# A change to a kernel

A Trainium2 kernel in Tile. Each change is traced through the code before it is run; then its result is given, and at the end why.

## The inputs

From the reference program:

~~~python
D_MODEL = 1024
BATCH = 1
SEQ = 1024
DEPTH = 1
GRID_W = 64
FN_GROUPS = 4
FN_GROUP_DIM = 64
FN_WIDTH = FN_GROUPS * FN_GROUP_DIM
NA_HEADS = 8
NA_HEAD_DIM = 64
NA_WIDTH = NA_HEADS * NA_HEAD_DIM
NA_KR_MAX = 8
NA_KC = 16
NA_QC = 16
NA_KCB = 2 * NA_KC
NA_NCB = GRID_W // NA_QC
NEG_INF = -1e30
SSM_GROUPS = 16
SSM_GROUP_DIM = 16
SSM_WIDTH = SSM_GROUPS * SSM_GROUP_DIM
SSM_STATE = 64
DT_MIN = 1e-3
DT_MAX = 1e-1
N_BRANCH = 3
D_FF = 4 * D_MODEL
D_IN = FN_WIDTH + 3 * NA_WIDTH + SSM_WIDTH + N_BRANCH * D_MODEL
RMS_EPS = 1e-6
kernel_name = 'hybrid_fnet_natten_s5_encoder'
_drawn_inputs = setup_inputs
def setup_inputs(seed: int = 0) -> dict:
    key = jax.random.key(seed)
    ks = jax.random.split(key, 24)
    L = DEPTH
    def nrm(i, shape, scale):
        return scale * jax.random.normal(ks[i], shape, jnp.float32)
    n_idx = jnp.arange(SSM_STATE, dtype=jnp.float32)
    shp_a = (L, 2, SSM_GROUPS, SSM_STATE)
    return {
        'x': nrm(0, (BATCH, SEQ, D_MODEL), 1.0),
        'g_mix': 1.0 + nrm(1, (L, D_MODEL), 0.01),
        'w_in': nrm(2, (L, D_MODEL, D_IN), D_MODEL ** -0.5),
        'na_rpb': nrm(3, (L, NA_HEADS, 2 * NA_KR_MAX - 1, 2 * NA_KC - 1), 0.02),
        'ssm_a_re': -0.5 + nrm(4, shp_a, 0.01),
        'ssm_a_im': math.pi * n_idx + nrm(5, shp_a, 0.01),
        'ssm_log_dt': jax.random.uniform(ks[6], (L, 2, SSM_GROUPS), jnp.float32,
                                         math.log(DT_MIN), math.log(DT_MAX)),
        'ssm_b_re': nrm(7, (L, 2, SSM_GROUPS, SSM_STATE, SSM_GROUP_DIM), (2 * SSM_GROUP_DIM) ** -0.5),
        'ssm_b_im': nrm(8, (L, 2, SSM_GROUPS, SSM_STATE, SSM_GROUP_DIM), (2 * SSM_GROUP_DIM) ** -0.5),
        'ssm_c_re': nrm(9, (L, 2, SSM_GROUPS, SSM_GROUP_DIM, SSM_STATE), 2 ** -0.5),
        'ssm_c_im': nrm(10, (L, 2, SSM_GROUPS, SSM_GROUP_DIM, SSM_STATE), 2 ** -0.5),
        'ssm_d': nrm(11, (L, SSM_WIDTH), 1.0),
        'w_glu': nrm(12, (L, SSM_WIDTH, SSM_WIDTH), SSM_WIDTH ** -0.5),
        'w_br_fn': nrm(13, (L, FN_WIDTH, D_MODEL), FN_WIDTH ** -0.5),
        'w_br_na': nrm(14, (L, NA_WIDTH, D_MODEL), NA_WIDTH ** -0.5),
        'w_br_ssm': nrm(15, (L, SSM_WIDTH, D_MODEL), SSM_WIDTH ** -0.5),
        'w_out': nrm(16, (L, D_MODEL, D_MODEL), D_MODEL ** -0.5),
        'g_ffn': 1.0 + nrm(17, (L, D_MODEL), 0.01),
        'w_up': nrm(18, (L, D_MODEL, D_FF), D_MODEL ** -0.5),
        'w_down': nrm(19, (L, D_FF, D_MODEL), D_FF ** -0.5),
        'g_final': 1.0 + nrm(20, (D_MODEL,), 0.01),
    }
def setup_inputs(seed=0):
    import zlib
    import numpy as np
    out = dict(_drawn_inputs(seed))
    spreads = {}
    factors = {'g_mix': 8.0, 'na_rpb': 29.078, 'ssm_a_re': 64.0, 'g_ffn': 33.291, 'g_final': 35.121}
    for name, (base, spread) in spreads.items():
        noise = np.random.default_rng([zlib.crc32(name.encode()), seed]).standard_normal(out[name].shape)
        drawn = base * np.exp(spread * noise) if base else spread * noise
        out[name] = __import__('jax').numpy.asarray(drawn.astype(out[name].dtype))
    for name, factor in factors.items():
        out[name] = (out[name] * factor).astype(out[name].dtype)
    return out
~~~

## The kernel

This version passes the check below. Parts that the changes do not touch are left out, as marked.

~~~python
import math
from contextlib import ExitStack
import numpy as np
import concourse.bass as bass
import concourse.tile as tile
from concourse import mybir
from concourse._compat import with_exitstack
F32 = mybir.dt.float32
F32R = mybir.dt.float32r
I32 = mybir.dt.int32
AF = mybir.ActivationFunctionType
ALU = mybir.AluOpType
P = 128
D = 1024
N = 1024
W = 64
H2 = 512
EPS = 1e-6
TC = 8
NK = 128
MAGIC = 12582912.0
LOG2E = 1.4426950408889634
LN2_HI = 0.693145751953125
LN2_LO = 1.42860682030941723212e-6
TWO_PI = 2.0 * math.pi
# ... lines 26 to 28 left out
EXP_C = [1.0 / math.factorial(i) for i in range(9)]
SIN_T = float(np.nextafter(np.float32(TWO_PI), np.float32(0)))
CS = (0, 8, 24, 32)
JT = (0, 1, 1, 2)
class Side:
    def __init__(self, gen, rate):
        self.gen = gen
        self.rate = rate
        self.credit = 0.0
        self.done = False
    def step(self):
        if not self.done:
            try:
                next(self.gen)
            except StopIteration:
                self.done = True
    def tick(self):
        self.credit += self.rate
        while self.credit >= 1.0 and not self.done:
            self.credit -= 1.0
            self.step()
    def finish(self):
        while not self.done:
            self.step()
class Trunk:
    def __init__(self, ctx, tc, aps):
# ... lines 55 to 57 left out
        self.sp = ctx.enter_context(tc.tile_pool(name="sp", bufs=36))
        self.wp = ctx.enter_context(tc.tile_pool(name="wp", bufs=4))
        self.mp = ctx.enter_context(tc.tile_pool(name="mp", bufs=21))
        self.cp = ctx.enter_context(tc.tile_pool(name="cp", bufs=1))
        self.tp = ctx.enter_context(tc.tile_pool(name="tp", bufs=1))
        self.pp = ctx.enter_context(tc.tile_pool(name="pp", bufs=8, space=bass.MemoryType.PSUM))
# ... lines 64 to 69 left out
        self.u_scr = self.nc.dram_tensor("u_scr", (256, 1024), F32, kind="Internal").ap()
        self.b_scr = self.nc.dram_tensor("b_scr", (8, 2, P, 1024), F32, kind="Internal").ap()
        self.y_scr = self.nc.dram_tensor("y_scr", (2, 8, 16, 8, 128), F32, kind="Internal").ap()
        self.t_scr = self.nc.dram_tensor("t_scr", (3, 8, P, 1024), F32, kind="Internal").ap()
        self.x_scr = self.nc.dram_tensor("x_scr", (8, P, 1024), F32, kind="Internal").ap()
        self.h_scr = self.nc.dram_tensor("h_scr", (16, 7, P, 512), F32, kind="Internal").ap()
        self.v_scr = self.nc.dram_tensor("v_scr", (4, W, 8, 4, P), F32, kind="Internal").ap()
    def name(self, s):
        self.n += 1
        return f"{s}_{self.n}"
    def s(self, shape, dt=F32, nm="s"):
        return self.sp.tile(shape, dt, tag="s", name=self.name(nm))
    def m(self, shape, dt=F32, nm="m"):
        return self.mp.tile(shape, dt, tag="m", name=self.name(nm))
    def c(self, shape, dt=F32, nm="c"):
        nm = self.name(nm)
        return self.cp.tile(shape, dt, tag=nm, name=nm)
    def tiny(self, shape, dt=F32, nm="t", bufs=4):
        return self.tp.tile(shape, dt, tag=nm, name=self.name(nm), bufs=bufs)
    def ps(self, shape):
        return self.pp.tile(shape, F32, tag="ps", name=self.name("ps"))
    def dma(self, out, in_):
        return self.nc.sync.dma_start(out=out, in_=in_)
    def tick(self):
        for s in list(self.sides):
            s.tick()
            if s.done:
                self.sides.remove(s)
    def side(self, gen, rate):
        s = Side(gen, rate)
        self.sides.append(s)
        return s
    def w_raw(self, i):
        if i >= len(self.wq) or i in self.wraw or i in self.wsplit:
            return
        src, shape = self.wq[i]
        t = self.wp.tile(shape, F32, tag="w", name=self.name("wr"))
        self.dma(t, src)
        self.wraw[i] = t
    def w_cut(self, i):
        if i >= len(self.wq) or i in self.wsplit:
            return
        self.w_raw(i)
        r = self.wraw.pop(i)
        shape = self.wq[i][1]
        big = shape[1] * shape[2] > 512
        hi = self.s(shape, F32R, "wh") if big else self.m(shape, F32R, "wh")
        lo = self.s(shape, F32R, "wl") if big else self.m(shape, F32R, "wl")
        self.nc.scalar.copy(hi, r)
        self.nc.vector.tensor_tensor(out=lo, in0=r, in1=hi.bitcast(F32), op=ALU.subtract)
        self.wsplit[i] = (hi, lo)
    def w_next(self, count=1, ahead=1, far=2):
        i = self.wpos
        self.wpos += count
        for j in range(i, i + count):
            self.w_cut(j)
        got = [self.wsplit.pop(j) for j in range(i, i + count)]
        self.w_ahead(ahead, far)
        return got
    def w_ahead(self, cut, raw):
        for j in range(self.wpos, self.wpos + raw):
            self.w_raw(j)
        for j in range(self.wpos, self.wpos + cut):
            self.w_cut(j)
    def mm(self, out, pairs, start=True, stop=True, more=False):
        last = len(pairs) - 1
        for i, (l, r) in enumerate(pairs):
            self.nc.tensor.matmul(out=out, lhsT=l, rhs=r, start=start and i == 0, stop=stop and i == last,
                                  skip_group_check=more)
    def mm_main(self, out, pairs, every=3):
        last = len(pairs) - 1
        for i, (l, r) in enumerate(pairs):
            self.nc.tensor.matmul(out=out, lhsT=l, rhs=r, start=i == 0, stop=i == last)
            if i % every == every - 1:
                self.tick()
    @staticmethod
    def three(lh, ll, rh, rl):
        return [(lh, rh), (lh, rl), (ll, rh)]
    def proj(self, w, act, half, blocks=False):
        wh, wl = w
        ps = self.ps([P, H2])
        pairs = []
        for k in range(8):
            rh, rl = (t[:, k % 2, :] for t in act[half][k // 2])
            if blocks:
                rh, rl = (t.rearrange("p (r j c) -> p j r c", j=4, c=16) for t in (rh, rl))
            pairs += self.three(wh[:, k, :], wl[:, k, :], rh, rl)
        self.mm_main(ps, pairs)
        return ps
    def split(self, hi, lo, src, scale=None):
        nc = self.nc
        if scale is None:
            nc.scalar.copy(hi, src)
            nc.vector.tensor_tensor(out=lo, in0=src, in1=hi.bitcast(F32), op=ALU.subtract)
        else:
            nc.scalar.mul(hi, src, scale)
            nc.vector.scalar_tensor_tensor(out=lo, in0=src, scalar=scale, in1=hi.bitcast(F32), op0=ALU.mult, op1=ALU.subtract)
    def rstd(self, ss):
        V = self.nc.vector
        y, h, t = (self.tiny([P, 1], F32, x, 4) for x in ("ry", "rh", "rt"))
        V.tensor_scalar(out=h, in0=ss, scalar1=-0.5 / D, scalar2=-0.5 * EPS, op0=ALU.mult, op1=ALU.add)
        V.tensor_scalar(out=y.bitcast(I32), in0=h.bitcast(I32), scalar1=-0.5, scalar2=519526879.0, op0=ALU.mult, op1=ALU.add)
        for _ in range(3):
            V.scalar_tensor_tensor(out=t, in0=y, scalar=h, in1=y, op0=ALU.mult, op1=ALU.mult)
            V.scalar_tensor_tensor(out=y, in0=t, scalar=1.5, in1=y, op0=ALU.add, op1=ALU.mult)
        return y
    def norm_a(self, x, h=None):
        q = self.s([P, D], F32, "h") if h is None else h
        ss = self.tiny([P, 1], F32, "ss", 4)
        self.nc.scalar.activation(q, x, AF.Square, accum_out=ss)
        h = x if h is None else h
        self.nc.vector.tensor_scalar_mul(h, x, self.rstd(ss))
        return h
    def norm_b(self, hs, act, half, k, g):
        ps = self.ps([P, H2])
        for j in range(4):
            self.nc.tensor.transpose(ps[:, P * j:P * j + P], hs[j][:, k * P:(k + 1) * P], self.ident)
        hi, lo = act[half][k // 2]
        self.split(hi[:, k % 2, :], lo[:, k % 2, :], ps, g[:, k:k + 1])
    def act_tiles(self, half, nm):
        return [(self.s([P, 2, H2], F32R, nm + "h"), self.s([P, 2, H2], F32R, nm + "l")) for _ in range(4)]
    def cmul(self, o, a, b, ta, tb, ea, eb, conj_b=False):
        M, S, A = ALU.mult, (ALU.add if conj_b else ALU.subtract), (ALU.subtract if conj_b else ALU.add)
        ea.tensor_tensor(out=ta, in0=a[0], in1=b[0], op=M)
        eb.tensor_tensor(out=tb, in0=a[1], in1=b[1], op=M)
        ea.tensor_tensor(out=o[0], in0=ta, in1=tb, op=S)
        ea.tensor_tensor(out=ta, in0=a[1], in1=b[0], op=M)
        eb.tensor_tensor(out=tb, in0=a[0], in1=b[1], op=M)
        ea.tensor_tensor(out=o[1], in0=ta, in1=tb, op=A)
    def stt(self, out, in0, scalar, in1, op0, op1, t):
        G = self.nc.gpsimd
        G.tensor_scalar(out=t, in0=in0, scalar1=scalar, scalar2=None, op0=op0)
        G.tensor_tensor(out=out, in0=t, in1=in1, op=op1)
    def exp16(self, out, x, t):
        G, V = self.nc.gpsimd, self.nc.vector
# ... lines 205 to 215 left out
    def ssm_params(self):
        nc, V, G, a = self.nc, self.nc.vector, self.nc.gpsimd, self.a
# ... lines 218 to 229 left out
        T = lambda i: pt[:, i, :]
        TT = lambda o, x, y, op: G.tensor_tensor(out=o, in0=x, in1=y, op=op)
        TS = lambda o, x, s1, s2, o1, o2: G.tensor_scalar(out=o, in0=x, scalar1=s1, scalar2=s2, op0=o1, **({} if o2 is None else {"op1": o2}))
# ... lines 233 to 327 left out
        V.tensor_tensor(out=ddiag, in0=dd.unsqueeze(2).to_broadcast([16, 16, 16]),
                        in1=self.eye16.unsqueeze(1).to_broadcast([16, 16, 16]), op=ALU.mult)
        self.ssm_dd = ddiag
        yield
    def renorm(self, c, s, t1, t2):
        V = self.nc.gpsimd
        V.tensor_tensor(out=t1, in0=c, in1=c, op=ALU.mult)
        V.tensor_tensor(out=t2, in0=s, in1=s, op=ALU.mult)
        V.tensor_tensor(out=t1, in0=t1, in1=t2, op=ALU.add)
        V.tensor_scalar(out=t1, in0=t1, scalar1=-0.5, scalar2=1.5, op0=ALU.mult, op1=ALU.add)
        V.tensor_tensor(out=c, in0=c, in1=t1, op=ALU.mult)
        V.tensor_tensor(out=s, in0=s, in1=t1, op=ALU.mult)
    def ssm_turn_a(self, q):
        V, G = self.nc.vector, self.nc.gpsimd
        sh = [P, 4, NK]
        f, n = self.m(sh, F32, "ef"), self.m(sh, F32, "en")
        tn = self.ssm_keep[:, 1, 4 * q:4 * q + 4]
        V.tensor_tensor(out=f, in0=tn.unsqueeze(2).to_broadcast(sh), in1=self.kidx.unsqueeze(1).to_broadcast(sh), op=ALU.mult)
        V.tensor_scalar(out=n, in0=f, scalar1=MAGIC, scalar2=None, op0=ALU.add)
        V.tensor_scalar(out=n, in0=n, scalar1=MAGIC, scalar2=None, op0=ALU.subtract)
        V.tensor_tensor(out=f, in0=f, in1=n, op=ALU.subtract)
        self.ssm_f.append((f, n))
    def ssm_turn_b(self, q):
        V, A = self.nc.vector, self.nc.scalar
        f, n = self.ssm_f[q]
        self.ssm_f[q] = None
        E = self.s([P, 2, 4, NK], F32, "E")
        A.activation(E[:, 1], f, AF.Sin, scale=SIN_T)
        A.activation(n, f, AF.Sin, scale=0.5 * SIN_T)
        A.activation(n, n, AF.Square)
        V.tensor_scalar(out=E[:, 0], in0=n, scalar1=-2.0, scalar2=1.0, op0=ALU.mult, op1=ALU.add)
        self.ssm_E.append(E)
    def ssm_prep(self, q):
        nc, V, G, A = self.nc, self.nc.vector, self.nc.gpsimd, self.nc.scalar
        g0 = 4 * q
        gs = slice(g0, g0 + 4)
        pa, bbar, bhat = self.ssm_pa, self.ssm_bb, self.ssm_bh
        def product(out, x, y, sh):
            t = self.m(sh, F32, "pt")
            V.tensor_tensor(out=t, in0=x[1], in1=y[1], op=ALU.mult)
            V.tensor_tensor(out=out[:, 0], in0=x[0], in1=y[0], op=ALU.mult)
            yield
            V.tensor_tensor(out=out[:, 0], in0=out[:, 0], in1=t, op=ALU.subtract)
            V.tensor_tensor(out=t, in0=x[1], in1=y[0], op=ALU.mult)
            yield
            V.tensor_tensor(out=out[:, 1], in0=x[0], in1=y[-1], op=ALU.mult)
            V.tensor_tensor(out=out[:, 1], in0=out[:, 1], in1=t, op=ALU.subtract if len(y) == 3 else ALU.add)
            yield
        U = self.m([P, 4, NK], F32, "U")
        self.dma(U, self.u_scr[64 * q:64 * q + 64].rearrange("(g c) (s k) -> (c s) g k", g=4, k=NK))
        AA = self.s([P, 2, 4, 8, 16], F32, "AA")
# ... lines 379 to 381 left out
        BB = self.s([P, 2, 4, 16, 8], F32, "BB")
# ... lines 383 to 385 left out
        AA = AA.rearrange("p i g s c -> p i g (s c)")
        bz = self.m([P, 2, 4, 64], F32, "bz")
        G.memset(bz, 0.0)
        for i in range(2):
            A.copy(bz[0:64, i, :, 0:16], bbar[0:64, i, gs, :])
            A.copy(bz[64:128, i, :, 32:48], bbar[64:128, i, gs, :])
        yield
        for _ in range(6 if q == 0 else 0):
            yield
        BT = self.s([P, 4, 2, P], F32, "BT")
        for b in range(2):
            ps = self.ps([P, 2, 2, P])
            for j in range(2):
                for i in range(2):
                    nc.tensor.transpose(ps[:, j, i, :], BB[:, i, 2 * b + j].rearrange("p c s -> p (c s)"), self.ident)
            A.copy(BT[:, 2 * b:2 * b + 2], ps)
            yield
        ps = self.ps([64, 4, P])
# ... lines 404 to 407 left out
        kt = self.m([16, 4, 16], F32, "kt")
        A.copy(kp[:, :, 7:15, :], psv[0:16])
        A.copy(kp[:, :, 0:7, :], psv[32:48, :, 0:7, :])
        A.copy(kt, psv[32:48, :, 7, :])
        yield
        V.tensor_tensor(out=kt, in0=kt, in1=self.ssm_dd[:, gs, :], op=ALU.add)
        V.tensor_tensor(out=kp[:, :, 7, :], in0=kp[:, :, 7, :], in1=kt, op=ALU.add)
        yield
        M = self.m([P, 4, P], F32, "M")
# ... lines 417 to 420 left out
    def ssm_data(self, q):
        nc, V, G, A = self.nc, self.nc.vector, self.nc.gpsimd, self.nc.scalar
        AA, BT, M, U = self.ssm_mat.pop(q)
        sh = [P, 4, NK]
        E = self.ssm_E[q]
        self.ssm_E[q] = None
        L = 4 * NK
        flat = lambda t: t.rearrange("p g k -> p (g k)")
        rz = self.m(sh, F32, "rz")
        V.tensor_tensor(out=rz, in0=self.ssm_keep[:, 0, 4 * q:4 * q + 4].unsqueeze(2).to_broadcast(sh),
                        in1=self.kmask.unsqueeze(1).to_broadcast(sh), op=ALU.mult)
# ... lines 432 to 439 left out
        V.tensor_tensor(out=ta, in0=pv[0], in1=E[:, 0], op=ALU.mult)
        V.tensor_tensor(out=tb, in0=pv[1], in1=E[:, 1], op=ALU.mult)
        yield
        V.tensor_tensor(out=tc_, in0=pv[1], in1=E[:, 0], op=ALU.mult)
        V.tensor_tensor(out=td, in0=pv[0], in1=E[:, 1], op=ALU.mult)
        yield
        V.tensor_tensor(out=ta, in0=ta, in1=tb, op=ALU.add)
        V.tensor_tensor(out=tc_, in0=tc_, in1=td, op=ALU.subtract)
# ... lines 448 to 458 left out
        V.tensor_tensor(out=ta, in0=zs[0], in1=E[:, 0], op=ALU.mult)
        V.tensor_tensor(out=tb, in0=zs[1], in1=E[:, 1], op=ALU.mult)
        yield
        V.tensor_tensor(out=td, in0=zs[1], in1=E[:, 0], op=ALU.mult)
        V.tensor_tensor(out=tc_, in0=zs[0], in1=E[:, 1], op=ALU.mult)
        yield
        V.tensor_tensor(out=ta, in0=ta, in1=tb, op=ALU.subtract)
        V.tensor_tensor(out=tc_, in0=tc_, in1=td, op=ALU.add)
        yield
        yield
        ps = self.ps(sh)
# ... lines 470 to 473 left out
        Y = self.m(sh, F32, "Y")
        A.copy(Y, ps)
        yield
        self.dma(self.y_scr[q // 2, :, :, q % 2 * 4:q % 2 * 4 + 4].rearrange("s c g k -> (s c) g k"), Y)
        self.y_done += 1
    def ssm_gelu(self, hf):
        V, G, A = self.nc.vector, self.nc.gpsimd, self.nc.scalar
# ... lines 481 to 491 left out
        V.scalar_tensor_tensor(out=t1, in0=t1, scalar=1.0 / 0.044715, in1=yT, op0=ALU.add, op1=ALU.mult)
        yield
        A.activation(t1, t1, AF.Tanh, scale=0.044715 * math.sqrt(2.0 / math.pi))
        yield
        V.scalar_tensor_tensor(out=g2, in0=t1, scalar=1.0, in1=yT, op0=ALU.add, op1=ALU.mult)
        self.g2[hf] = g2
        yield
    def ssm(self):
        self.g2, self.ssm_E, self.ssm_f, self.ssm_mat = {}, [], [], {}
        yield from self.ssm_params()
        def matrices():
            for q in range(4):
                while len(self.ssm_mat) > 1:
                    yield
                yield from self.ssm_prep(q)
        def data():
            for q in range(4):
                while q not in self.ssm_mat:
                    yield
                yield from self.ssm_data(q)
        glw = []
        def after():
            for hf in range(2):
                while self.y_done < 2 * hf + 2:
                    yield
                if hf == 1:
                    glw.append(self.m([P, 2, 2, P], F32, "glw"))
                    self.dma(glw[0], self.a["w_glu"])
                yield from self.ssm_gelu(hf)
        self.y_done = 0
        gens = [data(), matrices(), after()]
        while gens:
            for g in list(gens):
                try:
                    next(g)
                except StopIteration:
                    gens.remove(g)
            yield
        nc, V, A = self.nc, self.nc.vector, self.nc.scalar
        wh, wl = self.m([P, 2, 2, P], F32R, "glh"), self.m([P, 2, 2, P], F32R, "gll")
        self.split(wh, wl, glw.pop())
        g = []
        for hf in range(2):
            gh, gl = self.s([P, 1024], F32R, "gh"), self.s([P, 1024], F32R, "gl")
            self.split(gh, gl, self.g2[hf].rearrange("p s k -> p (s k)"), 0.5)
            g.append((gh, gl))
            yield
        for _ in range(3):
            yield
        for o in range(2):
            y3 = self.s([P, NK, 8], F32, "y3")
            for half in range(2):
                ps = self.ps([P, H2])
                pairs = []
                for k in range(2):
                    sl = slice(half * H2, half * H2 + H2)
                    pairs += self.three(wh[:, o, k, :], wl[:, o, k, :], g[k][0][:, sl], g[k][1][:, sl])
                self.mm(ps, pairs)
                tg = self.m([P, 4, NK], F32, "tg")
                A.activation(tg, ps.rearrange("p (s k) -> p s k", k=NK), AF.Tanh, scale=0.5)
                yield
                s4 = slice(4 * half, 4 * half + 4)
                V.scalar_tensor_tensor(out=y3[:, :, s4].rearrange("p k s -> p s k"), in0=tg, scalar=1.0,
                                       in1=self.g2[o][:, s4, :], op0=ALU.add, op1=ALU.mult)
                yield
            yield from self.spill(o, y3.rearrange("p k s -> p (k s)"), 0.25)
        self.spilled.add("ssm")
    def spill(self, ct, y, scale=None):
        hi, lo = self.s([P, N], F32R, "sph"), self.s([P, N], F32R, "spl")
        self.split(hi, lo, y, scale)
        yield
        self.dma(self.b_scr[ct, 0], hi.bitcast(F32))
        self.dma(self.b_scr[ct, 1], lo.bitcast(F32))
        yield
    def unspill(self, ct0, kt):
        got = []
        for k in range(kt):
            row = []
            if kt == 4:
                t = [self.s([P, N], F32R, "act") for _ in range(2)]
                for i in range(2):
                    self.dma(t[i].bitcast(F32), self.b_scr[ct0 + k, i])
                row = [tuple(x[:, H2 * half:H2 * half + H2] for x in t) for half in range(2)]
            else:
                for half in range(2):
                    t = [self.m([P, H2], F32R, "act") for _ in range(2)]
                    for i in range(2):
                        self.dma(t[i].bitcast(F32), self.b_scr[ct0 + k, i, :, H2 * half:H2 * half + H2])
                    row.append(tuple(t))
            got.append(row)
        return got
    def fft(self):
        nc, V, A, G = self.nc, self.nc.vector, self.nc.scalar, self.nc.gpsimd
        ct = self.m([P, 2, 256], F32R, "ct")
        G.dma_start(out=ct, in_=self.a["dft_c"].rearrange("i p x -> p i x"))
        cols = self.tiny([P, 4, 2], F32R, "alt", 1)
        G.dma_start(out=cols, in_=self.a["dft_n"])
        Y = [self.s([P, N], F32, "yf") for _ in range(2)]
        for par in range(2):
            tab = [[self.s([P, 2, 2, 256], F32R, "pt") for _ in range(2)] for _ in range(2)]
            for i in range(2):
                for b in range(2):
                    G.dma_start(out=tab[i][b], in_=self.a["dft_p"][par, i, b])
            yield
            for u in range(2):
                zh, zl = self.zf[u][par]
                vh, vl = self.s([P, 4, 256], F32R, "vh"), self.s([P, 4, 256], F32R, "vl")
                for b in range(2):
                    ps = self.ps([P, 2, 256])
                    for i in range(2):
                        t = slice((2 * b + i) * P, (2 * b + i + 1) * P)
                        self.mm(ps[:, i, :], self.three(zh[:, t], zl[:, t], ct[:, 0, :], ct[:, 1, :]))
                    yield
                    self.split(vh[:, 2 * b:2 * b + 2, :], vl[:, 2 * b:2 * b + 2, :], ps)
                    yield
                pa, pb = self.ps([P, H2]), self.ps([P, H2])
                for ps, cs in ((pa, 0), (pb, 1)):
                    pairs = []
                    for nt in range(4):
                        c = slice(cs * P, cs * P + P)
                        th, tl = tab[0][nt // 2][:, nt % 2, cs, :], tab[1][nt // 2][:, nt % 2, cs, :]
                        pairs += self.three(vh[:, nt, c], vl[:, nt, c], th, tl)
                    self.mm(ps[:, 0:256], pairs)
                    yield
                if par == 0:
                    pairs = []
                    for nt in range(4):
                        pairs += [(vh[:, nt, 0:P], cols[:, nt, :]), (vl[:, nt, 0:P], cols[:, nt, :])]
                    self.mm(pa[:, 256:258], pairs)
                bs = self.m([P, 256], F32, "bs")
                A.copy(bs, pb[:, 0:256])
                yield
                y = Y[u]
                if par == 0:
                    V.tensor_tensor(out=y[:, 0:H2:2], in0=pa[:, 0:256], in1=bs, op=ALU.subtract)
                    V.tensor_copy(y[:, H2:H2 + 1], pa[:, 256:257])
                    V.tensor_tensor(out=y[:, H2 + 2:N:2][:, ::-1], in0=pa[:, 1:256], in1=bs[:, 1:256], op=ALU.add)
                else:
                    V.tensor_tensor(out=y[:, 1:H2:2], in0=pa[:, 0:256], in1=bs, op=ALU.subtract)
                    V.tensor_tensor(out=y[:, H2 + 1:N:2][:, ::-1], in0=pa[:, 0:256], in1=bs, op=ALU.add)
                yield
        for u in range(2):
            yield from self.spill(6 + u, Y[u])
        self.spilled.add("fn")
    def attn_in(self, ps, half, qk, is_q):
        nc, V, A = self.nc, self.nc.vector, self.nc.scalar
        sl = slice(half * H2, half * H2 + H2)
        for h in range(2):
            own, oth = slice(64 * h, 64 * h + 64), slice(64 - 64 * h, 128 - 64 * h)
            if is_q:
                t = qk["q", h]
                A.mul(t[own, sl], ps[own], 0.125)
                V.scalar_tensor_tensor(out=t[oth, sl], in0=ps[own], scalar=0.125, in1=t[own, sl].bitcast(F32),
                                       op0=ALU.mult, op1=ALU.subtract)
            else:
                t, lo = qk["k", h], qk["kl", h]
                A.copy(t[own, sl], ps[own])
                self.dma(t[oth, sl].bitcast(F32), t[own, sl].bitcast(F32))
                V.tensor_tensor(out=lo[own, sl], in0=ps[own], in1=t[own, sl].bitcast(F32), op=ALU.subtract)
                self.dma(lo[oth, sl].bitcast(F32), lo[own, sl].bitcast(F32))
    def attn_pair(self, pr, qk):
        nc, V, A, G = self.nc, self.nc.vector, self.nc.scalar, self.nc.gpsimd
        grid = lambda t: t.rearrange("p (r c) -> p r c", c=W)
        vj, bm, st = {}, {}, {}
        OT = self.s([P, N], F32, "OT")
        OTv = grid(OT)
        units = [(h, j, half) for j in range(4) for half in range(2) for h in range(2)]
        nu = len(units)
        def load_v(i):
            h, j = i % 2, i // 2
            t = self.m([P, 4, P], F32R, "vj")
            src = self.v_scr[:, CS[j]:CS[j] + 32, 2 * pr + h].rearrange("r c g x -> r c (g x)")
            G.dma_start(out=t.rearrange("p g x -> p (g x)").bitcast(F32), in_=src)
            vj[h, j] = t
        def bias(u):
            h, j, half = units[u]
            t = self.m([P, 384], F32, "bm")
            G.dma_start(out=t, in_=self.a["rpb"][2 * pr + h, half, JT[j]])
            bm[u] = t
        def scores(u):
            h, j, half = units[u]
            c0 = H2 * half + P * j
            at = (slice(None), slice(4 * half, 4 * half + 12), slice(CS[j], CS[j] + 32))
            ps = self.ps([P, H2])
            self.mm(ps[:, 0:384], [(qk["q", h][:, c0:c0 + P], grid(qk[k, h])[at]) for k in ("k", "kl")])
            sm = self.m([P, 384], F32, "sm")
            mx = self.tiny([P, 1], F32, "mx", 4)
            V.tensor_tensor_reduce(out=sm, in0=ps[:, 0:384], in1=bm.pop(u), scale=-1.0, scalar=3.0e38,
                                   op0=ALU.add, op1=ALU.min, accum_out=mx)
            st[u] = (sm, mx)
        def power(u):
            sm, mx = st[u]
            su = self.tiny([P, 1], F32, "su", 4)
            A.activation(sm, sm, AF.Exp, bias=mx, scale=-1.0, accum_out=su)
            st[u] = (sm, su)
        def weights(u):
            sm, su = st[u]
            rc = self.tiny([P, 1], F32, "rc", 4)
            V.reciprocal(rc, su)
            if u % 2:
                A.mul(sm, sm, rc)
            else:
                V.tensor_scalar_mul(sm, sm, rc)
            st[u] = sm
        def turn(u):
            h, j, half = units[u]
            sm = st.pop(u)
            ps = self.ps([P, 3, P])
            for i in range(3):
                nc.tensor.transpose(ps[:, i, :], sm[:, i * P:(i + 1) * P], self.ident)
            st["p", u] = p = self.s([P, 2, 3, P], F32R, "p")
            self.split(p[:, 0], p[:, 1], ps)
        def values(u):
            h, j, half = units[u]
            ps = self.ps([P, 2, 2, P])
            vt = vj.pop((h, j))
            for hf in range(2):
                p = st.pop(("p", u - 2 + 2 * hf))
                for i in range(3):
                    nc.tensor.matmul(out=ps[:, hf], lhsT=vt[:, i + hf, :], rhs=p[:, :, i, :],
                                     start=i == 0, stop=i == 2)
            st["o", u] = ps
        def out(u):
            h, j, half = units[u]
            ps = st.pop(("o", u))
            hs, ot = slice(64 * h, 64 * h + 64), slice(64 * (1 - h), 64 * (1 - h) + 64)
            tmp = self.m([P, 2, P], F32, "ot")
            A.copy(tmp[hs], ps[ot, :, 0])
            V.tensor_tensor(out=tmp[hs], in0=ps[hs, :, 1], in1=tmp[hs], op=ALU.add)
            V.tensor_tensor(out=OTv[hs, :, 16 * j:16 * j + 16].rearrange("p (h r) c -> p h r c", h=2),
                            in0=ps[hs, :, 0].rearrange("p h (r c) -> p h r c", c=16), in1=tmp[hs].rearrange("p h (r c) -> p h r c", c=16), op=ALU.add)
        load_v(0)
        for i in range(4):
            bias(i)
        yield
        load_v(1)
        yield
        yield
        for _ in range(4):
            yield
        for i in range(nu + 8):
            if 0 <= i - 2 < nu:
                weights(i - 2)
            if i >= 8 and units[i - 8][2] == 1:
                out(i - 8)
            if i < nu:
                scores(i)
            if 0 <= i - 4 < nu:
                turn(i - 4)
            if i < nu:
                power(i)
            if i >= 6 and i - 6 < nu and units[i - 6][2] == 1:
                values(i - 6)
            if i + 4 < nu:
                bias(i + 4)
            if i % 2 == 1 and i // 2 + 2 < 8:
                load_v(i // 2 + 2)
            yield
        yield from self.spill(2 + pr, OT)
    def consts(self):
        nc = self.nc
        k = self.c([P, 400], F32, "konst")
        self.dma(k, self.a["konst"])
        self.gs = self.c([P, 2, 8], F32, "gs")
        self.dma(self.gs, self.a["gs"])
        self.ident = k[:, 0:P]
        self.sigma = k[:, P:P + 1]
        self.eye16 = k[0:16, 0:16]
        self.kidx = k[:, 144:272]
        self.kmask = k[:, 272:400]
    def g_row(self, nm):
        t = self.s([P, D], F32, nm)
        self.nc.gpsimd.dma_start(out=t, in_=self.a[nm].partition_broadcast(P))
        return t
    def queue(self):
        a = self.a
        wi = lambda i: (a["w_in"][i], [P, 8, P])
        q = [wi(14), wi(15)]
        q += [(a["w_v"][i], [P, 2, H2]) for i in range(4)]
        for step in self.steps:
            if step[0] == "q":
                q += [wi(2 + int(step[1])), wi(6 + int(step[1]))]
            elif step == "fn":
                q += [wi(0), wi(1)]
            elif step[0] in "tg":
                bi, d = int(step[1]), int(step[2])
                nm, br, kt, _ = self.order[bi]
                if step[0] == "t" or (bi, d) not in self.early:
                    q += [wi(16 + 8 * br + d)]
                if step[0] == "t":
                    self.early.add((bi, d))
                else:
                    q += [(a["w_br_" + nm][d], [P, kt, P])]
        q += [(a["w_out"][0, i], [P, 2, H2]) for i in range(4)]
        q += [(a["w_out"][1, i // 2][:, i % 2:i % 2 + 1, :], [P, 1, H2]) for i in range(8)]
        self.wq = q
    def run(self):
        nc, V, A, G = self.nc, self.nc.vector, self.nc.scalar, self.nc.gpsimd
        self.order = (("ssm", 2, 2, 0), ("na", 1, 4, 2), ("fn", 0, 2, 6))
        self.steps = ("t10 t11 q0 t12 q1 t13 t14 q2 t15 q3 t16 t17 fn u0 g00 g01 g02 at g03 g04 g05 g06 g07 u1 "
                      "g10 g11 g12 g13 g14 g15 u2 g16 g17 g20 g21 g22 g23 g24 g25 g26 g27").split()
        self.early = set()
        self.queue()
        self.zf, self.spilled = [], set()
        xs = []
        def load_x():
            xs.append(self.s([P, D], F32, "x"))
            t = len(xs) - 1
            self.dma(xs[t], self.a["x"][t * P:(t + 1) * P, :])
        load_x()
        self.consts()
        for _ in range(3):
            load_x()
        self.w_raw(0)
        self.w_raw(1)
        for _ in range(4):
            load_x()
        hT = []
        uts = [self.s([P, 8, NK], F32, "uT") for _ in range(2)]
        for t in range(4):
            self.norm_a(xs[t])
        self.w_cut(0)
        for half in range(2):
            hT.append(self.act_tiles(half, "hT"))
            for k in range(8):
                self.norm_b(xs[4 * half:4 * half + 4], hT, half, k, self.gs[:, 0])
                if half == 0 and k == 3:
                    self.w_cut(1)
            xs[4 * half:4 * half + 4] = [None] * 4
            if half == 0:
                ws = self.w_next(2, 0, 1)
                for t in range(4, 8):
                    self.norm_a(xs[t])
            for i in range(2):
                ps = self.proj(ws[i], hT, half)
                A.copy(uts[i][:, :, 64 * half:64 * half + 64].rearrange("p s k -> p k s"), ps.rearrange("p (k s) -> p k s", s=8))
        ssm = Side(self.ssm(), 0.4)
        del xs
        for i in range(2):
            self.dma(self.u_scr[P * i:P * i + P], uts[i].rearrange("p s k -> p (s k)"))
        del uts, ws
        wv = self.w_next(4, 1, 2)
        self.sides.append(ssm)
        for t in range(8):
            half, c0 = t // 4, (t % 4) * P
            ps = self.ps([P, H2])
            pairs = []
            for k in range(8):
                rh, rl = hT[half][k // 2]
                pairs += self.three(rh[:, k % 2, c0:c0 + P], rl[:, k % 2, c0:c0 + P], wv[k // 2][0][:, k % 2, :], wv[k // 2][1][:, k % 2, :])
            self.mm_main(ps, pairs)
            vt = self.s([P, 8, 2, 64], F32R, "vt")
            psv = ps.rearrange("p (h c) -> p h c", c=64)
            self.split(vt[:, :, 0, :], vt[:, :, 1, :], psv)
            r = 2 * (t % 2)
            self.dma(self.v_scr[r:r + 2, :, :, t // 2].rearrange("r c h x -> (r c) h x"),
                     vt.rearrange("p h i c -> p h (i c)").bitcast(F32))
        del wv, rh, rl
        heads = {}
        def qk_in(pr):
            qk = {}
            for i in range(2):
                w = self.w_next(1, 1, 2)[0]
                for h in range(2):
                    qk["qk"[i], h] = self.s([P, N], F32R, "qk")
                    if i == 1:
                        qk["kl", h] = self.s([P, N], F32R, "qk")
                for half in range(2):
                    self.attn_in(self.proj(w, hT, half, i == 0), half, qk, i == 0)
            heads[pr] = qk
        def attention():
            for pr in range(4):
                while pr not in heads:
                    yield
                yield from self.attn_pair(pr, heads.pop(pr))
        def fn_in():
            for i in range(2):
                w = self.w_next(1, 1, 2)[0]
                ps0 = self.proj(w, hT, 0)
                ps1 = self.proj(w, hT, 1)
                t1 = self.m([P, H2], F32, "ft")
                A.copy(t1, ps1)
                zh, zl = self.s([P, 2, H2], F32R, "fh"), self.s([P, 2, H2], F32R, "fl")
                for par, op in enumerate((ALU.add, ALU.subtract)):
                    z = self.m([P, H2], F32, "fz")
                    V.tensor_tensor(out=z, in0=ps0, in1=t1, op=op)
                    self.split(zh[:, par], zl[:, par], z)
                self.zf.append([(zh[:, par], zl[:, par]) for par in range(2)])
        acc = [None] * 8
        mg = [[None] * 2 for _ in range(4)]
        acts = {}
        def gate(bi, d):
            nm, br, kt, ct = self.order[bi]
            act = acts[bi]
            early = (bi, d) in self.early
            if early:
                wb, = self.w_next(1, 1, 2)
            else:
                wg, wb = self.w_next(2, 1, 2)
            if bi == 0:
                acc[d] = self.s([P, N], F32, "mg")
            for half in range(2):
                sl = slice(half * H2, half * H2 + H2)
                tg = self.m([P, H2], F32, "tg")
                if early:
                    self.dma(tg, self.t_scr[bi, d][:, sl])
                else:
                    ps = self.proj(wg, hT, half)
                    A.activation(tg, ps, AF.Tanh, scale=0.5)
                pb = self.ps([P, H2])
                pairs = []
                for k in range(kt):
                    pairs += self.three(wb[0][:, k, :], wb[1][:, k, :], *act[k][half])
                self.mm_main(pb, pairs)
                if bi == 0:
                    V.scalar_tensor_tensor(out=acc[d][:, sl], in0=tg, scalar=1.0, in1=pb, op0=ALU.add, op1=ALU.mult)
                    continue
                V.scalar_tensor_tensor(out=tg, in0=tg, scalar=1.0, in1=pb, op0=ALU.add, op1=ALU.mult)
                V.tensor_tensor(out=acc[d][:, sl], in0=acc[d][:, sl], in1=tg, op=ALU.add)
                if bi == 2:
                    for q in (2 * half, 2 * half + 1):
                        if d % 4 == 0:
                            mg[q][d // 4] = (self.s([P, 4, 256], F32R, "mh"), self.s([P, 4, 256], F32R, "ml"))
                        hi, lo = mg[q][d // 4]
                        self.split(hi[:, d % 4, :], lo[:, d % 4, :], acc[d][:, 256 * q:256 * q + 256], 0.5)
            if bi == 2:
                acc[d] = None
        def logits(bi, d):
            wg, = self.w_next(1, 1, 2)
            for half in range(2):
                ps = self.proj(wg, hT, half)
                tg = self.m([P, H2], F32, "tg")
                A.activation(tg, ps, AF.Tanh, scale=0.5)
                self.dma(self.t_scr[bi, d][:, half * H2:half * H2 + H2], tg)
        at, fft = None, None
        need = (lambda: ssm, lambda: at, lambda: fft)
        def fetch(bi):
            need[bi]().finish()
            acts[bi] = self.unspill(self.order[bi][3], self.order[bi][2])
# ... lines 931 to 955 left out
        def channels(half, k):
            ps = self.ps([P, H2])
            for j in range(4):
                nc.tensor.transpose(ps[:, P * j:P * j + P], hp[4 * half + j][:, k * P:(k + 1) * P], self.ident)
            if k < 4:
                ra[half, k] = self.s([P, 2, H2], F32, "ra")
            t = ra[half, k % 4][:, k // 4]
            raw[half][k] = t
            A.mul(t, ps, self.gs[:, 1, k:k + 1])
            return ps
        def operand(j, kk, src):
            t = self.s([P, 2, H2], F32R, "fb")
            fb[j][kk] = t
            self.split(t[:, 0], t[:, 1], src)
        ff = FeedForward(self, fb, lambda j: more_operands(j))
        x1 = [self.s([P, D], F32, "x1") for _ in range(8)]
        for c in range(2):
            wo = self.w_next(4 + 4 * c, 8 if c == 0 else 0, 8 if c == 0 else 1)
            cs = slice(c * H2, c * H2 + H2)
            for t in range(8):
                xr = self.m([P, H2], F32, "xr")
# ... lines 977 to 979 left out
                for k in range(8):
                    mh, ml = mg[t // 2][k // 4]
                    ts_ = slice((t % 2) * P, (t % 2) * P + P)
                    wh, wl = (w[:, k % 2, :] for w in wo[k // 2]) if c == 0 else (w[:, 0, :] for w in wo[k])
                    pairs += self.three(mh[:, k % 4, ts_], ml[:, k % 4, ts_], wh, wl)
# ... lines 985 to 1036 left out
class FeedForward:
    AHEAD_UP = 6
    AHEAD_SUMS = 9
    AHEAD_DOWN = 5
    RAW_DOWN = 9
    FIRST = 3
    GROUP = 4
    PAIRS = 16
    def __init__(self, trunk, fb, more_operands):
        self.t = trunk
        self.nc = trunk.nc
        self.fb = fb
        self.more_operands = more_operands
        self.wu, self.ua, self.uw, self.ub = {}, {}, {}, {}
        self.hid, self.keep = {}, {}
        self.wd, self.da, self.dops, self.banks = {}, {}, {}, {}
    def split(self, nm, src):
        t = self.t.s([P, 2, H2], F32R, nm)
        self.t.split(t[:, 0], t[:, 1], src)
        return t
    def up_load(self, c):
        if c >= self.PAIRS or c in self.wu:
            return
        self.wu[c] = []
        for i in range(2):
            r = self.t.s([P, 8, P], F32, "wu") if c == self.FIRST - 1 else self.t.wp.tile([P, 8, P], F32, tag="w", name=self.t.name("wu"))
            self.t.dma(r, self.t.a["w_up"][2 * c + i])
            self.wu[c].append(r)
    def up_block(self, c, i, h):
        return self.wu[c][i - 1][:, 4 * h - 4:4 * h, :].rearrange("p k x -> p (k x)")
    def up_sum(self, c, j):
        if j in (1, 2, 4):
            return
        a = lambda i, h: self.up_block(c, i, h)
        u = self.ua
        x, y, op = {5: lambda: (a(2, 1), a(2, 2), ALU.add), 6: lambda: (u[c, 5], a(1, 1), ALU.subtract),
                    3: lambda: (a(1, 2), u[c, 6], ALU.subtract), 7: lambda: (a(1, 1), a(2, 1), ALU.subtract)}[j]()
        u[c, j] = self.t.m([P, H2], F32, "us")
        self.nc.vector.tensor_tensor(out=u[c, j], in0=x, in1=y, op=op)
    def up_prep(self, c, j):
        src = self.up_block(c, 1 if j < 4 else 2, 1 if j == 1 else 2) if j in (1, 2, 4) else self.ua[c, j]
        self.uw[c, j] = self.split("uw", src)
        if j == 3:
            del self.ua[c, 5], self.ua[c, 6], self.ua[c, 3]
        if j == 7:
            del self.ua[c, 7]
        if j == 4:
            del self.wu[c]
    def up_run(self, c, j):
        t, nc, V, A, G = self.t, self.nc, self.nc.vector, self.nc.scalar, self.nc.gpsimd
# ... lines 1087 to 1091 left out
        ps = self.ub[c, row]
        pairs = []
        for kk in range(4):
            f = self.fb[j][kk]
            ks = slice(kk * P, kk * P + P)
            pairs += t.three(w[:, 0, ks], w[:, 1, ks], f[:, 0], f[:, 1])
        t.mm(ps, pairs, start=first, more=not first)
        if c == self.PAIRS - 1:
            self.fb[j] = None
        if j in (1, 5, 6):
            k = t.m([P, H2], F32, "k")
            A.copy(k, ps)
            self.keep[c, j] = k
            return
# ... lines 1106 to 1136 left out
    def combine(self, x, y, op):
        o = self.t.m([P, H2], F32, "hs")
        self.nc.vector.tensor_tensor(out=o, in0=x, in1=y, op=op)
        return o
    def store(self, c, j, x):
        self.nc.gpsimd.dma_start(out=self.t.h_scr[c, j - 1], in_=x)
    def down_load(self, g, j, p):
        if j in (1, 2):
            t = self.t
            self.wd[g, p, j] = (t.wp.tile([P, D], F32, tag="w", name=t.name("wd")) if j == 1 else t.s([P, D], F32, "wd"))
            self.down_block(g, p, j, 0)
        elif j == 6:
            for i in (1, 2):
                self.down_block(g, p, i, 1)
    def down_block(self, g, p, i, h):
        cs = slice(h * H2, h * H2 + H2)
        self.t.dma(self.wd[g, p, i][:, cs], self.t.a["w_down"][2 * (self.GROUP * g + p) + i - 1][:, 0, cs])
    def sum_load(self, r, h):
        for q in range(4):
            t, cs = 4 * r + q, slice(h * H2, h * H2 + H2)
            if self.x1[t] is None:
                self.x1[t] = self.t.s([P, D], F32, "x1")
            self.t.dma(self.x1[t][:, cs], self.t.x_scr[t][:, cs])
    def down_raw(self, g, j, p):
        r = self.t.m([P, H2], F32, "da")
        self.t.dma(r, self.t.h_scr[self.GROUP * g + p, j - 1])
        self.da[g, j, p] = r
    def down_prep(self, g, j, p):
        V = self.nc.vector
        b = {(i, h): self.wd[g, p, i][:, h * H2 - H2:h * H2] for i in (1, 2) for h in (1, 2) if (g, p, i) in self.wd}
        T = self.ua
# ... lines 1168 to 1188 left out
    def down_mm(self, g, j, p, tiles, start, stop):
        a, b = self.dops[g, j, p]
        for q in tiles:
            ts_ = slice(q * P, q * P + P)
            self.t.mm(self.banks[j][q], self.t.three(a[:, 0, ts_], a[:, 1, ts_], b[:, 0], b[:, 1]), start=start, stop=stop, more=j not in (1, 2, 5))
    def down_run(self, g, j, p):
# ... lines 1195 to 1208 left out
        for q in range(4):
            t = 4 * at[0] + q
            cs = slice(at[1] * H2, at[1] * H2 + H2)
            if final:
                for i in range(self.GROUP):
# ... lines 1214 to 1224 left out
    def square(self, t, h, cs):
        if t not in self.o:
            self.o[t] = self.t.s([P, D], F32, "o")
        q = self.t.m([P, cs.stop - cs.start], F32, "sq")
        self.nc.scalar.activation(q, self.x1[t][:, cs], AF.Square, accum_out=self.ss[:, h, t:t + 1])
    def weigh(self, t, h):
        cs = slice(h * H2, h * H2 + H2)
        self.nc.vector.tensor_tensor(out=self.o[t][:, cs], in0=self.x1[t][:, cs], in1=self.g_fin[:, cs], op=ALU.mult)
    def leave(self, ts):
        tr, A, V = self.t, self.nc.scalar, self.nc.vector
        n, at = len(ts), slice(ts[0], ts[-1] + 1)
        y, h, t = (tr.tiny([P, 4], F32, x, 4)[:, 0:n] for x in ("ry", "rh", "rt"))
        V.tensor_tensor(out=t, in0=self.ss[:, 0, at], in1=self.ss[:, 1, at], op=ALU.add)
        V.tensor_scalar(out=h, in0=t, scalar1=-0.5 / D, scalar2=-0.5 * EPS, op0=ALU.mult, op1=ALU.add)
        V.tensor_scalar(out=y.bitcast(I32), in0=h.bitcast(I32), scalar1=-0.5, scalar2=519526879.0, op0=ALU.mult, op1=ALU.add)
# ... lines 1240 to 1246 left out
        for i, k in enumerate(ts):
            o = self.o[k]
            late = 1 if k < 4 else 0
            for c in (1 - late, late):
                cs = slice(c * H2, c * H2 + H2)
                if c == late:
                    V.scalar_tensor_tensor(out=o[:, cs], in0=self.x1[k][:, cs], scalar=y[:, i:i + 1], in1=self.g_fin[:, cs], op0=ALU.mult, op1=ALU.mult)
# ... lines 1254 to 1256 left out
    def upto(self, name, steps, i, ahead, what):
        at = self.done.get(name, 0)
        for s in steps[at:i + ahead + 1]:
            what(*s)
        self.done[name] = max(at, min(len(steps), i + ahead + 1))
    def begin(self):
        n, first = self.PAIRS, range(self.FIRST)
        up = [(c, j) for j in (1, 2, 5, 6, 3, 7) for c in first]
        for c in range(self.FIRST, n):
            up.append((c, 1))
            up += [(k, 4) for k in (first if c == self.FIRST else (c - 1,))]
            up += [(c, j) for j in (2, 5, 6, 3, 7)]
        up.append((n - 1, 4))
        self.up = up
        self.done = {}
        for c in first:
            self.up_load(c)
    def early(self, count):
        self.upto("prep", self.up, count - 1, 0, self.up_prep)
# ... lines 1276 to 1302 left out
    def up_sum_of(self, c, j):
        self.up_load(c)
        self.up_sum(c, j)
    def down_feed(self, down, upto, i, most_raw=99, most_ops=99):
        def raw(g, j, p):
            self.down_raw(g, j, p)
            self.down_load(g, j, p)
            if g == 0 and p == (3 if j == 1 else 1) and j in (1, 5, 7, 4):
                self.sum_load(*{1: (0, 0), 5: (0, 1), 7: (1, 1), 4: (1, 0)}[j])
        upto("raw", down, i, min(self.RAW_DOWN, most_raw), raw)
        if most_ops >= 0:
            upto("ops", down, i, min(self.AHEAD_DOWN, most_ops), self.down_prep)
@with_exitstack
def tile_encoder(ctx: ExitStack, tc: tile.TileContext, aps):
    t = Trunk(ctx, tc, aps)
    t.run()
def _cut(x):
    f = np.asarray(x, np.float64)
    hi = f.astype(np.float32)
    b = hi.view(np.uint32).astype(np.uint64)
    b = ((b + 0x7FF + ((b >> 12) & 1)) >> 12) << 12
    hi = b.astype(np.uint32).view(np.float32)
    return hi, (f - hi).astype(np.float32)
# ... lines 1326 to 1403 left out
def kernel(**inputs):
# ... lines 1405 to 1408 left out
    for name, a in layout(inputs).items():
        arrays[f"in_{name}"] = a
        aps[name] = nc.dram_tensor(f"in_{name}", a.shape, mybir.dt.from_np(a.dtype), kind="ExternalInput").ap()
    aps["out"] = nc.dram_tensor("out_0_dram", (N, D), F32, kind="ExternalOutput").ap()
# ... lines 1413 to 1417 left out
~~~

## The check

Each version is built for the chip and then run in the instruction-level simulator with its race detector on. The run must end, and the outputs must be finite and agree with the reference within bounds. A version can fail by a data race, a semaphore race, a deadlock, NaN or inf, wrong values, a read of memory that it has not written, or a refusal by the build. The simulator fills memory that was never written with NaN and refuses most reads of bytes that still belong to an earlier tile. Tile gives a tile its slot at its first write; tiles of one tag take their slots in the order in which the code first writes them, while other ready work may be reordered; a deadlock over slots is found when the kernel is built.

## Change 1, to the kernel above

~~~diff
--- before.py
+++ after.py
@@ -714,12 +714,12 @@
         def out(u):
             h, j, half = units[u]
             ps = st.pop(("o", u))
-            hs, ot = slice(64 * h, 64 * h + 64), slice(64 * (1 - h), 64 * (1 - h) + 64)
+            hs = slice(64 * h, 64 * h + 64)
             tmp = self.m([P, 2, P], F32, "ot")
-            A.copy(tmp[hs], ps[ot, :, 0])
-            V.tensor_tensor(out=tmp[hs], in0=ps[hs, :, 1], in1=tmp[hs], op=ALU.add)
+            A.copy(tmp[0:64], ps[64:128, :, 0])
+            V.tensor_tensor(out=tmp[0:64], in0=ps[0:64, :, 1], in1=tmp[0:64], op=ALU.add)
             V.tensor_tensor(out=OTv[hs, :, 16 * j:16 * j + 16].rearrange("p (h r) c -> p h r c", h=2),
-                            in0=ps[hs, :, 0].rearrange("p h (r c) -> p h r c", c=16), in1=tmp[hs].rearrange("p h (r c) -> p h r c", c=16), op=ALU.add)
+                            in0=ps[0:64, :, 0].rearrange("p h (r c) -> p h r c", c=16), in1=tmp[0:64].rearrange("p h (r c) -> p h r c", c=16), op=ALU.add)
         load_v(0)
         for i in range(4):
             bias(i)
~~~

### Trace

1. The diff has one hunk, in `out(u)` of `attn_pair`.
 - `ot` is dropped, and `hs` stays for the output only.
 - `A.copy` now writes `tmp[0:64]` from `ps[64:128, :, 0]` for both heads.
 - The first `V.tensor_tensor` reads `ps[0:64, :, 1]` and `tmp[0:64]`, and writes `tmp[0:64]`.
 - The last one still writes `OTv[hs, ...]` but reads `ps[0:64, :, 0]` and `tmp[0:64]`.
 - The `m`-tag tile, the PSUM tile from `values` and `OT` are touched. No shape, tag or count changes.

2. What lies in the PSUM rows? The V store fills `vt = [P, 8, 2, 64]` with `self.split(vt[:, :, 0, :], vt[:, :, 1, :], psv)`: hi first, lo second, for all eight heads. It goes out as `"p h i c -> p h (i c)"`. `load_v` picks head `2 * pr + h` and keeps those 128 columns as `x`. So `lhsT=vt[:, i + hf, :]` puts Vhi channels on output partitions 0:64 and Vlo channels on 64:128, whatever `h` is.

3. The moving operand is `p[:, :, i, :]`, that is hi weights then lo weights. Hence `ps[0:64, hf, 0]` = Vhi·Phi, `ps[0:64, hf, 1]` = Vhi·Plo, `ps[64:128, hf, 0]` = Vlo·Phi and `ps[64:128, hf, 1]` = Vlo·Plo.

4. Head h=0 (u=2, the first call, at i=10): `hs` is 0:64, and the old `ot` was 64:128. All three instructions are the same as before and give Vlo·Phi + Vhi·Plo + Vhi·Phi.

5. Head h=1 (u=3): the old code gave Vhi·Phi from `ps[0:64, :, 0]`, then `ps[64:128, :, 1]` = Vlo·Plo, then `ps[64:128, :, 0]` = Vlo·Phi. It lacked Vhi·Plo and carried the tiny Vlo·Plo. Does the new code lose a term? It sums Vlo·Phi + Vhi·Plo + Vhi·Phi, the full three-term product. The two versions differ only by products with a lo part, and the new one is nearer to the exact product. The values question closes in favour of the change.

6. Does channel x still land in its row? Old: `ps[64 + x]` to `OT[64 + x]`. New: `ps[x]` to `OT[64 + x]` through `OTv[hs]` with `hs` = 64:128. PSUM row x holds channel x of head 1 by step 2. The rows match what `spill(2 + pr, OT)` sends on. The last unit pair, u=14 and 15 (j=3), writes columns 48:64 in the same manner, and u=6, 7 write columns 16:32.

7. Is a Vector instruction with inputs at partition 0 and output at partition 64 legal? The new final instruction has in0 in PSUM at 0, in1 in SBUF at 0 and the output in SBUF at 64, over 64 partitions each. The Trainium skill's model of held Vector instructions judges input and output start quadrants separately, and its hang needs two SBUF tensor inputs in different quadrants; here only one input is in SBUF. The compiler rule NCC_IBIR297 compares SBUF inputs, and there is one. `attn_in` has the same geometry in `out=t[oth, sl], in0=ps[own], in1=t[own, sl]`. Only one tensor input is from PSUM, and it is fp32. The ScalarE copy from 64 to 0 is exactly the h=0 form.

8. Could unwritten bytes of `tmp` be read? `A.copy` writes partitions 0:64, both `[2, P]` blocks. The in-place add reads and writes 0:64, and the last add reads 0:64. Rows 64:128 of the tile are neither written nor read. For `OT`, h=0 writes 0:64 and h=1 writes 64:128, for all j and both halves of rows, so the spill reads only written data.

9. Shapes: `ps[0:64, :, 0]` is [64, 2, 128], and rearranged [64, 2, 8, 16]. `tmp[0:64]` rearranges the same way. The `OTv` side is [64, 2, 8, 16] from 16 rows by 16 columns. They agree.

10. Races: ScalarE and VectorE both read the one bank of `ps`. The first add reads `tmp`, which the copy wrote, so it waits for the copy; the second add reads `tmp` after the first. Both Vector reads thus follow the Scalar read. `values` wrote the bank under the same tile, and its matmul groups for hf=0 and hf=1 run in order, with the second `start` clearing bits, not data. The next user of the bank waits for the tile's release, which depends on all accessors.

11. Slots: one `m` tile per call is still first written by `A.copy`, at the same place in code. The pool order and the number of live tiles are unchanged, so no new cycle over slots arises. `ot` as a name has no other reader in `attn_pair`; the name string `"ot"` is separate.

12. The riskiest new access is the h=1 read of `ps[0:64]` into `OTv[64:128]`. It is closed by `vt[:, :, 0, :]` being hi for every head and by one PSUM plus one SBUF input at the same partition. No fault was found; the forecast is that the version passes.

Verdict before the run: it passes the check (chance of passing: 95 in 100).

### Result

The version passed the check. It also gave the right result on a Trainium2 chip.

## Why change 1 passed

A near version read memory that it had not written, or went out of bounds:

~~~text
RuntimeError: Attempt to read data for sbuf tensor ot_384_1980 (id: 308) accessed memory that's potentially conflicting with
  - z_329_1804 (line 83, id: 266)
~~~

From that version to this one:

~~~diff
--- before.py
+++ after.py
@@ -720,5 +720,5 @@
             V.tensor_tensor(out=tmp[0:64], in0=ps[0:64, :, 1], in1=tmp[0:64], op=ALU.add)
             V.tensor_tensor(out=OTv[hs, :, 16 * j:16 * j + 16].rearrange("p (h r) c -> p h r c", h=2),
-                            in0=ps[0:64, :, 0].rearrange("p h (r c) -> p h r c", c=16), in1=tmp[hs].rearrange("p h (r c) -> p h r c", c=16), op=ALU.add)
+                            in0=ps[0:64, :, 0].rearrange("p h (r c) -> p h r c", c=16), in1=tmp[0:64].rearrange("p h (r c) -> p h r c", c=16), op=ALU.add)
         load_v(0)
         for i in range(4):
~~~

The easiest place to break is head 1, where `hs` is 64:128 while the scratch now lives in rows 0:64. `A.copy(tmp[0:64], ps[64:128, :, 0])` writes those rows, the first add updates them in place, and the last add reads `in1=tmp[0:64]`. Only the output keeps `hs`, so `OT` still gets head 1 in 64:128.

The values hold because `self.split(vt[:, :, 0, :], vt[:, :, 1, :], psv)` puts hi channels in PSUM rows 0:64 and lo channels in 64:128 for every head. The three terms are Vlo·Phi, Vhi·Plo and Vhi·Phi; the old head 1 had Vlo·Plo in place of Vhi·Plo.

The near version differs only in `in1=tmp[hs]`. For head 0 that is the same slice. For head 1 it is rows 64:128, which no instruction writes. The message names the `ot` tile as read and `z_329_1804` as the tile whose bytes conflict: leftover data of another tile, likely the slot's earlier owner. The rule is from the message and the check: the simulator refuses most reads of bytes still belonging to another tile. In the kernel before the change, copy, add and last read all used `tmp[hs]`.

The trace in hindsight. Step 8 decided it: copy, in-place add and last add all stay on rows 0:64 of `tmp`, which is precisely where the near version fails. Steps 2 to 6 settle the values; recounted, the first `out` is u=2 at i=10, u=6 and 7 fill columns 16:32, and u=14 and 15 fill 48:64. The run and the chip result settle the doubt of step 7, inputs starting at partition 0 with the output at 64, for this instruction. No step rested on left-out lines.

To carry over. When a scratch tile's partition range is changed from a per-head slice to a fixed one, check for each head that every read of the scratch uses the rows just written, and that only the final output keeps the per-head slice.
